# A change to a kernel

A Trainium2 kernel in raw Bass. Each change is traced through the code before it is run; then its result is given, and at the end why.

## The inputs

From the reference program:

~~~python
D_MODEL = 1024
BATCH = 1
SEQ = 256
DEPTH = 1
MEM_LEN = 256
DA_HEADS = 4
DA_QK_DIM = 64
DA_V_DIM = 2 * DA_QK_DIM
DA_QK_WIDTH = DA_HEADS * 2 * DA_QK_DIM
DA_WIDTH = DA_HEADS * DA_V_DIM
Q_BLOCK = 128
HG_HEADS = 4
HG_K = 128
HG_V = 128
HG_WIDTH = HG_HEADS * HG_K
HG_CHUNK = 64
CA_HEADS = 4
CA_DIM = 128
CA_WIDTH = CA_HEADS * CA_DIM
N_BRANCH = 3
IN_WIDTHS = (DA_QK_WIDTH, DA_QK_WIDTH, DA_WIDTH,
             HG_WIDTH, HG_WIDTH, HG_HEADS * HG_V, HG_HEADS * HG_V,
             CA_WIDTH, N_BRANCH * D_MODEL)
IN_TOTAL = sum(IN_WIDTHS)
N_EXPERTS = 16
N_GROUPS = 4
EXPERTS_PER_GROUP = N_EXPERTS // N_GROUPS
TOP_K = 2
D_EXPERT = 512
EPS = 1e-6
kernel_name = "hybrid_diffattn_hgrn2_memxattn_groupmoe"
_drawn_inputs = setup_inputs
def setup_inputs(seed: int = 0) -> dict:
    key = jax.random.key(seed)
    ks = jax.random.split(key, 20)
    f32 = jnp.float32
    D = D_MODEL
    n = lambda k, shape, s: jax.random.normal(k, shape, f32) * s
    return {
        "x": n(ks[0], (BATCH, SEQ, D), 1.0),
        "mem": n(ks[1], (BATCH, MEM_LEN, D), 1.0),
        "g_mix": 1.0 + n(ks[2], (DEPTH, D), 0.02),
        "w_in": n(ks[3], (DEPTH, D, IN_TOTAL), D ** -0.5),
        "da_lambda": n(ks[4], (DEPTH, 4, DA_QK_DIM), 0.1),
        "da_sub_g": 1.0 + n(ks[5], (DEPTH, DA_V_DIM), 0.02),
        "hg_lower_bounds": n(ks[6], (DEPTH, HG_WIDTH), 0.1),
        "hg_out_g": 1.0 + n(ks[7], (DEPTH, HG_V), 0.02),
        "g_mem": 1.0 + n(ks[8], (DEPTH, D), 0.02),
        "w_mem_kv": n(ks[9], (DEPTH, D, 2 * CA_WIDTH), D ** -0.5),
        "w_branch": n(ks[10], (DEPTH, N_BRANCH, DA_WIDTH, D), DA_WIDTH ** -0.5),
        "w_out": n(ks[11], (DEPTH, D, D), 0.5 * D ** -0.5),
        "g_ffn": 1.0 + n(ks[12], (DEPTH, D), 0.02),
        "w_router": n(ks[13], (D, N_EXPERTS), D ** -0.5),
        "router_bias": n(ks[14], (N_EXPERTS,), 0.01),
        "w_exp_gate": n(ks[15], (DEPTH, N_EXPERTS, D, D_EXPERT), D ** -0.5),
        "w_exp_up": n(ks[16], (DEPTH, N_EXPERTS, D, D_EXPERT), D ** -0.5),
        "w_exp_down": n(ks[17], (DEPTH, N_EXPERTS, D_EXPERT, D), 0.5 * D_EXPERT ** -0.5),
        "g_final": 1.0 + n(ks[18], (D,), 0.02),
    }
def setup_inputs(seed=0):
    import zlib
    import numpy as np
    out = dict(_drawn_inputs(seed))
    spreads = {}
    factors = {'da_lambda': 58.724,
     'hg_out_g': 20.341,
     'g_mem': 8.0,
     'g_final': 8.447,
     'da_sub_g': 5.471,
     'g_ffn': 3.359}
    for name, (base, spread) in spreads.items():
        noise = np.random.default_rng([zlib.crc32(name.encode()), seed]).standard_normal(out[name].shape)
        drawn = base * np.exp(spread * noise) if base else spread * noise
        out[name] = __import__('jax').numpy.asarray(drawn.astype(out[name].dtype))
    for name, factor in factors.items():
        out[name] = (out[name] * factor).astype(out[name].dtype)
    return out
~~~

## The kernel

This version passes the check below. Parts that the changes do not touch are left out, as marked.

~~~python
from contextlib import ExitStack
import concourse.bass as bass
from concourse import mybir
ALU = mybir.AluOpType
ACT = mybir.ActivationFunctionType
AX_X = mybir.AxisListType.X
F32 = mybir.dt.float32
F32R = mybir.dt.float32r
I32 = mybir.dt.int32
P = 128
SEQ = 256
TT = SEQ // P
D = 1024
KT = D // P
HEADS = 4
W = 512
WT = W // P
QK = 64
HALF = W
EPS = 1e-6
LAM_INIT = 0.2
NEG = -1.0e30
N_EXPERTS = 16
PAIRS = N_EXPERTS // 2
GROUPS = 4
SLOTS = P // 2
ROUNDS = SEQ // SLOTS
SLOT = 4096
# ... lines 29 to 35 stand in the diff
            "gate_ca0": 12, "gate_ca1": 13}
UNITS = ["hg_f", "hg_q", "hg_i", "hg_g", "da_q", "da_k", "da_v", "mv", "mk", "ca_q",
         "gate_hg0", "gate_hg1", "gate_da0", "gate_da1", "gate_ca0", "w_hg", "gate_ca1",
         "w_da", "w_ca", "w_out0", "w_out1"]
NU = len(UNITS)
TURNED = {"hg_f", "hg_q", "da_q", "da_k", "mk", "ca_q"}
BRANCH = {"w_da": 0, "w_hg": 1, "w_ca": 2}
JOBS = []
for _u in UNITS:
    JOBS += [(_u, 0), (_u, 1)] if _u in BRANCH else [(_u, 0)]
NJ = len(JOBS)
PARTS = [2 if _u in BRANCH else 4 for _u, _ in JOBS]
ACT_JOBS = [n for n, (u, _) in enumerate(JOBS) if u not in BRANCH and not u.startswith("w_out")]
GATE_AT = {"gate_hg0": 0, "gate_hg1": 1, "gate_da0": 2, "gate_da1": 3, "gate_ca0": 4, "gate_ca1": 0}
LEVELS = [0, 1, 2, 4, 8, 16, 32, 64, 128]
NL = len(LEVELS)
HG_STEPS = [[0], [1, 2], [3], [4, 5], [6], [7], [8]]
# ... lines 53 to 71 stand in the diff
        work.append(("ca_t", job - 12))
    if 11 <= job < 11 + HEADS:
        work.append(("ca_s", job - 11))
    if job == 16:
        work += [("da_y", 0), ("da_y", 1)]
# ... lines 77 to 83 stand in the diff
def schedule():
    order = []
    chunks = [(n, q) for n in range(NJ) for q in range(PARTS[n])]
    done = 0
    for n in range(NJ):
        beside = side_work(n - 1) if n else []
        share = -(-len(beside) // PARTS[n])
        early = JOBS[n][0] in BRANCH or JOBS[n][0].startswith("w_out")
        for q in range(PARTS[n]):
            order.append(("part", n, q))
            if q == PARTS[n] - 1 and early:
                order.append(("read", n, 0))
            if done + 4 < len(chunks):
                order.append(("split", *chunks[done + 4]))
            done += 1
            order += [("side", *w) for w in beside[q * share:(q + 1) * share]]
        if not early:
            order.append(("read", n, 0))
    return order
def build(nc, x_in, mem_in, g_mix, w_in, da_lambda, da_sub_g, lower, out_g, g_mem, w_mem_kv,
          w_branch, w_out, g_ffn, w_router, router_bias, w_gate, w_up, w_down, g_final, out):
    with ExitStack() as ctx:
        def sem(name):
            return ctx.enter_context(nc.semaphore(name))
        bank = [ctx.enter_context(nc.psum_tensor(f"bank{i}", [P, 512], F32)) for i in range(8)]
# ... lines 109 to 116 left out
        act_hi = at_("act_hi", 72, KT, SEQ, dt=F32R)
# ... lines 118 to 122 left out
        f_t = at_("f_t", 148, HEADS, SEQ)
        qp_t = at_("qp_t", 152, HEADS, SEQ)
        o_da = at_("o_da", 156, TT, HEADS, P)
        mv = at_("mv", 160, TT, W)
        ks_t = at_("ks_t", 164, HEADS, SEQ)
        at = at_("at", 168, 2 * HEADS, P)
        cross = at_("cross", 172, HEADS, P)
# ... lines 130 to 132 left out
        tmp = at_("tmp", 180, D)
        v_hg = at_("v_hg", 184, TT, W)
        g_hg = at_("g_hg", 188, TT, W)
# ... lines 136 to 142 left out
        sub_gain = at_("sub_gain", 204.25, P)
        hg_gain = at_("hg_gain", 204.75, P)
        small = at_("small", 205.25, 160)
        wr = at_("wr", 205.875, KT, N_EXPERTS)
        bias_r = at_("bias_r", 206.375, N_EXPERTS)
        lower_t = at_("lower_t", 206.4375, HEADS)
        ints = at_("ints", 206.5, SLOTS, dt=I32)
# ... lines 150 to 152 left out
        q_da = at_("q_da", 132, HEADS, SEQ)
        k_da = at_("k_da", 136, HEADS, SEQ)
        mem_hi = at_("mem_hi", 140, KT, SEQ, dt=F32R)
        mem_lo = at_("mem_lo", 120, KT, SEQ, dt=F32R)
        mk_t = at_("mk_t", 144, HEADS, SEQ)
        q_ca = at_("q_ca", 140, HEADS, SEQ)
        merged = at_("merged", 140, TT, D)
        o_hg = at_("o_hg", 148, TT, HEADS, P)
        p_ca_t = at_("p_ca_t", 170, TT, SEQ)
        y_hi = {b: at_(f"y{b}_hi", kib, HEADS, SEQ, dt=F32R) for b, kib in ((1, 164), (0, 188), (2, 184))}
        y_lo = {b: at_(f"y{b}_lo", kib, HEADS, SEQ, dt=F32R) for b, kib in ((1, 172), (0, 192), (2, 148))}
# ... lines 164 to 174 left out
        before = p_da_t[:, 0:P]
        ones = p_da_t[:, P:2 * P]
        slot_no = p_da_t[:, 2 * P:2 * P + SLOTS]
        falling = p_da_t[:, 3 * P - N_EXPERTS:3 * P]
        route = p_da[:, :, :].rearrange("p m s -> p (m s)")
        PAD = N_EXPERTS + 2
        note = route[:, 320:580]
        def route_buf(n, cols=N_EXPERTS):
# ... lines 183 to 190 left out
        ss_h, v_h, y_h, n_h = (small[:, i:i + 8] for i in (32, 40, 48, 56))
# ... lines 192 to 215 left out
        squares_done, normed_ready = sem("squares_done"), sem("normed_ready")
# ... lines 217 to 224 left out
        hgo_done, hgo_read, hgn_ready = sem("hgo_done"), sem("hgo_read"), sem("hgn_ready")
# ... lines 226 to 229 left out
        dao_done, dao_read, dan_ready = sem("dao_done"), sem("dao_read"), sem("dan_ready")
# ... lines 231 to 237 left out
        logits_done, logits_exp, hot_ready, rank_done, routed = (
            sem(n) for n in ("logits_done", "logits_exp", "hot_ready", "rank_done", "routed"))
# ... lines 240 to 242 left out
        gate_sig, expert_act = sem("gate_sig"), sem("expert_act")
# ... lines 244 to 246 left out
        scat_done, scat_read = sem("scat_done"), sem("scat_read")
# ... lines 248 to 284 left out
        def _(sp):
# ... lines 286 to 296 left out
            smalls = gains[1:] + [
                (sub_gain[:, :], bcast(da_sub_g[0])), (hg_gain[:, :], bcast(out_g[0])),
# ... lines 299 to 302 left out
            for dst, src in smalls:
                sp.dma_start(dst, src, allow_slow_non_contiguous=dst.shape[-1] in (HEADS, KT))\
                    .then_inc(small_loaded, 16)
            for n, u in enumerate(UNITS):
# ... lines 307 to 315 left out
                elif u in ("mk", "mv"):
                    src = w_kv_v[:, 0 if u == "mk" else 1]
                elif u in BRANCH:
# ... lines 319 to 323 left out
            def load_quad(quad, first):
                for m in range(6 * QUAD):
# ... lines 326 to 328 left out
                    if isinstance(quad, int) and quad == 0 and m < 8:
                        if m == 0:
                            sp.wait_ge(job_done, jobs_with(UNITS.index("w_hg")))
                            sp.wait_ge(day_done, 2)
                            sp.wait_ge(cao_done, HEADS)
                        elif m < 6:
# ... lines 335 to 343 left out
            sp.wait_ge(routed, 1)
            many = sp.value_load(ints[0:1, 0:1])
# ... lines 346 to 354 left out
        def _(pool):
            steps = [0]
            def then(ins):
                steps[0] += 1
                ins.then_inc(pool_step, 1)
                pool.wait_ge(pool_step, steps[0])
# ... lines 361 to 384 left out
            pool.wait_ge(dao_done, HEADS)
            then(pool.iota(ints[:, 0:SLOTS], pattern=[[1, SLOTS]], base=1, channel_multiplier=0))
            then(pool.tensor_copy(slot_no, ints[:, 0:SLOTS]))
            then(pool.iota(ints[:, 0:N_EXPERTS], pattern=[[-1, N_EXPERTS]], base=N_EXPERTS, channel_multiplier=0))
            then(pool.tensor_copy(falling, ints[:, 0:N_EXPERTS]))
# ... lines 390 to 402 left out
        def _(act):
            steps = [0]
            def then(ins):
                steps[0] += 1
                ins.then_inc(act_step, 1)
                act.wait_ge(act_step, steps[0])
# ... lines 409 to 411 left out
            def squares(src, loaded=None):
                for t in range(TT):
# ... lines 414 to 416 left out
                    act.activation(tmp[:, :], src[:, t, :], ACT.Square, accum_out=ss_x[:, t:t + 1])\
# ... lines 418 to 430 left out
            def round_turned(dst, k0, b, count, gains=None):
                act.wait_ge(turned_done, count)
                if gains is None:
                    last = act.activation(dst[:, k0:k0 + 2, :],
                                          bank[b][:, :].rearrange("p (k s) -> p k s", k=2), ACT.Copy)
                else:
                    for k in range(2):
                        last = act.activation(dst[:, k0 + k, :], bank[b][:, k * SEQ:(k + 1) * SEQ], ACT.Copy,
                                              scale=gains[:, k0 + k:k0 + k + 1])
                last.then_inc(turned_read, 1)
            def norm_tile(src, dst, n):
                act.wait_ge(root_ready, n)
                act.activation(dst[:, 0, :], src[:, 0, :], ACT.Copy, scale=y_x[:, 0:1])\
                    .then_inc(normed_ready, 1)
# ... lines 445 to 449 left out
            for b in range(4):
                round_turned(act_hi, 2 * b, b, b + 1, gain_t[0])
            split_chunk(0, 2)
            split_chunk(0, 3)
            act.wait_ge(lam_ready, 1)
            act.activation(lam_w[:, 2:4], lam_w[:, 0:2], ACT.Exp).then_inc(lam_exp, 1)
            act.activation(lb_w[:, 4:8], lb_w[:, 0:4], ACT.Exp).then_inc(lam_exp, 1)
            def halves(dst):
                return [dst[:, 0:512], dst[:, 512:1024]]
            flat = lambda b: b[:, :, :].rearrange("p a s -> p (a s)")
            copies = {"hg_i": v_hg, "da_q": q_da, "da_k": k_da, "da_v": v_da, "mk": mk_t, "mv": mv, "ca_q": q_ca}
            def read_job(n):
                u, _ = JOBS[n]
                b = [bank[2 * (n % 2)], bank[2 * (n % 2) + 1]]
                act.wait_ge(job_done, n + 1)
                last = None
                if u in copies:
                    for i, d in enumerate(halves(flat(copies[u]))):
                        last = act.activation(d, b[i][:, :], ACT.Copy)
                elif u == "hg_f":
# ... lines 470 to 478 stand in the diff
                    for i, d in enumerate(halves(tmp)):
                        last = act.activation(d, b[i][:, :], ACT.Sigmoid)
                else:
                    if u == "gate_ca1":
                        act.wait_ge(dve_read, 2)
                    for i in range(2):
                        last = act.activation(gates[:, GATE_AT[u], i, :], b[i][:, :], ACT.Sigmoid)
                last.then_inc(act_read, 1)
            for what, n, k in ORDER:
                if what == "split":
                    split_chunk(n, k)
                elif what == "read":
                    if n in ACT_JOBS:
                        read_job(n)
                    if JOBS[n][0].startswith("w_out"):
                        half = int(JOBS[n][0][-1])
                        for t in range(TT):
                            act.wait_ge(x2_ready, 2 * half + t + 1)
                            n_square[0] += 1
                            act.activation(tmp[:, 0:W], x[:, t, half * W:(half + 1) * W], ACT.Square,
                                           accum_out=ss_half[:, 2 * half + t:2 * half + t + 1])\
                                .then_inc(squares_done, 1)
                            act.wait_ge(squares_done, n_square[0])
                elif what == "side":
                    kind = n
                    if kind == "mem_squares":
                        act.wait_ge(mem_loaded, 16)
                        act.wait_ge(normed_ready, 2)
                        squares(mem)
                    if kind == "mem_norm":
                        norm_tile(mem, mem_n, 2)
                    if kind == "mem_t":
                        act.wait_ge(small_loaded, 16 * 8)
# ... lines 512 to 524 stand in the diff
                    if kind == "hg_y":
                        act.wait_ge(hgy_done, k + 1)
                        act.activation(flat(y_hi[1])[:, k * 512:(k + 1) * 512], bank[4 + 2 * k][:, :],
                                       ACT.Copy).then_inc(hgy_read, 1)
                    if kind == "da_s":
                        act.wait_ge(das_max, k + 1)
                        for m in range(2):
                            for t in range(TT):
                                c = slice(0, P) if t == 0 else slice(P, 3 * P)
                                col = 2 * m + t
                                last = act.activation(p_da[:, m, c], p_da[:, m, c], ACT.Exp,
                                                      bias=mx[:, col:col + 1], scale=QK ** -0.5,
                                                      accum_out=sm[:, col:col + 1])
                        last.then_inc(das_exp, 1)
                    if kind == "da_t":
                        act.wait_ge(dat_done, k + 1)
                        act.activation(p_da_t[:, :], bank[7][:, 0:384], ACT.Copy).then_inc(dat_read, 1)
                    if kind == "da_y":
                        act.wait_ge(day_done, k + 1)
                        act.activation(flat(y_hi[0])[:, k * 512:(k + 1) * 512], bank[4 + 2 * k][:, :],
# ... lines 545 to 560 left out
            for b in range(2):
                round_turned(x2_t, 4 + 2 * b, 6 + b, 15 + b, gain_t[2])
# ... lines 563 to 565 left out
            for t in range(TT):
                act.activation(score[:, t, :], bank[t][:, 0:N_EXPERTS], ACT.Exp,
# ... lines 568 to 599 left out
            def round_(r):
                read_pick(r * (PAIRS + 1))
                with act.Fori(0, PAIRS // QUAD) as q:
                    for j in range(QUAD):
                        pair(r, q * QUAD + j)
            round_(0)
            act.wait_ge(routed, 1)
            many = act.value_load(ints[0:1, 0:1])
            with act.If(many > SLOTS):
                with act.Fori(1, ROUNDS) as r:
                    round_(r)
# ... lines 611 to 613 left out
        def _(pe):
# ... lines 615 to 623 left out
            pe.wait_ge(normed_ready, 2)
            turn(normed, range(4), 0)
            def job_part(n, q):
# ... lines 627 to 629 left out
                if q == 0:
# ... lines 631 to 639 left out
                    if u in BRANCH and half == 0:
                        pe.wait_ge(*{0: (day_rest, 2), 1: (hgy_rest, 2), 2: (cao_rest, HEADS)}[BRANCH[u]])
# ... lines 642 to 648 left out
                x_hi, x_lo, kn = act_hi, act_lo, KT
                if u in ("mv", "mk"):
                    x_hi, x_lo = mem_hi, mem_lo
                elif u in BRANCH:
# ... lines 653 to 670 left out
            def hg_p(l):
# ... lines 672 to 678 left out
                for h in range(HEADS):
# ... lines 680 to 694 left out
            def hg_o(t):
# ... lines 696 to 698 left out
                for h in range(HEADS):
# ... lines 700 to 739 left out
            def ca_s(h):
                if h == 0:
                    pe.wait_ge(das_read, HEADS)
# ... lines 743 to 760 left out
            def ca_o(h):
                pe.wait_ge(cat_read, h + 1)
                if h == 0:
                    pe.wait_ge(dao_read, HEADS)
# ... lines 765 to 770 left out
            def turn_merge(half):
                pe.wait_ge(day_rest, 2)
                pe.wait_ge(cao_rest, HEADS)
# ... lines 774 to 794 left out
            def logits(half):
                pe.wait_ge(turned_read, 14 + 2 * half)
                for t in range(TT):
                    for k in range(4 * half, 4 * half + 4):
                        last = pe.matmul(bank[t][:, 0:N_EXPERTS],
                                         x2_t[:, k, t * P:(t + 1) * P], wr[:, k, :],
                                         start=(k == 0), stop=(k == KT - 1))
                if half == 1:
                    last.then_inc(logits_done, 1)
            for what, n, k in ORDER:
                if what == "part":
                    job_part(n, k)
                elif what == "side":
                    kind = n
                    if kind == "mem_t":
                        pe.wait_ge(normed_ready, 4)
                        turn(mem_n, range(4, 8), 4)
                    elif kind == "turn_merge":
                        turn_merge(k)
                    elif kind == "x2_t":
                        turn_x2(0)
                    elif kind == "logits":
                        logits(0)
                    elif kind == "hg_p":
                        hg_p(k)
                    elif kind == "hg_o":
# ... lines 821 to 827 stand in the diff
                        turn_heads(o_hg, k, 4 + 2 * k, hgy_done)
                    elif kind == "da_s":
                        da_s(k)
                    elif kind == "da_t":
                        da_t(k)
                    elif kind == "da_o":
# ... lines 834 to 840 stand in the diff
                        turn_heads(o_da, k, 4 + 2 * k, day_done)
                    elif kind == "ca_s":
                        ca_s(k)
                    elif kind == "ca_t":
                        ca_t(k)
                    elif kind == "ca_o":
                        ca_o(k)
            turn_x2(1)
            logits(1)
            fill(FILL)
            pe.wait_ge(hot_ready, 1)
            pe.wait_ge(consts_made, 3)
            rk = [bank[1][:, 0:N_EXPERTS], bank[1][:, N_EXPERTS:2 * N_EXPERTS], bank[0][:, 0:N_EXPERTS]]
            pe.matmul(rk[0], before, hot[:, 0, :], start=True, stop=True)
            pe.matmul(rk[1], before, hot[:, 1, :], start=True, stop=False)
            pe.matmul(rk[1], ones, hot[:, 0, :], start=False, stop=True).then_inc(rank_done, 1)
            pe.matmul(rk[2], ones, hot[:, 0, :], start=True, stop=False)
            pe.matmul(rk[2], ones, hot[:, 1, :], start=False, stop=True).then_inc(rank_done, 1)
            def pick(g):
# ... lines 860 to 869 left out
            def expert_mm(b, lhs, kind, quad, j, cols=slice(0, W)):
                kn = KT if kind < 2 else WT
                ws = []
                for e in range(2):
# ... lines 874 to 876 left out
                    ws.append(slot[s][:, :].rearrange("p (k n) -> p k n", k=kn))
# ... lines 878 to 882 left out
            def pair(r, q, j):
# ... lines 884 to 888 left out
                pe.wait_ge(scat_read, i * 4 + 1)
# ... lines 890 to 893 left out
                pe.wait_ge(expert_act, i + 1)
# ... lines 895 to 899 left out
                pe.wait_ge(expert_act, i + 2)
# ... lines 901 to 913 left out
                for t in range(TT):
                    for c in range(2):
# ... lines 916 to 918 left out
                        if n >= 1:
                            pe.wait_ge(scat_read, i * 4 + n)
# ... lines 921 to 923 left out
            def round_(r):
                pick(r * (PAIRS + 1))
                with pe.Fori(0, PAIRS // QUAD) as q:
                    for j in range(QUAD):
                        pair(r, q, j)
            fill(1)
            pe.wait_ge(xn_ready, 2)
            round_(0)
            pe.wait_ge(routed, 1)
            many = pe.value_load(ints[0:1, 0:1])
            with pe.If(many > SLOTS):
                with pe.Fori(1, ROUNDS) as r:
                    round_(r)
        @block.vector
        def _(dve):
            steps = [0]
            def then(ins):
                steps[0] += 1
                ins.then_inc(dve_step, 1)
                dve.wait_ge(dve_step, steps[0])
            def flat(b):
                return b[:, :, :].rearrange("p a s -> p (a s)")
            def root(ss, v, y, n, width, ready=None):
                then(dve.tensor_scalar(v, ss, 1.0 / width, EPS, ALU.mult, ALU.add))
                then(dve.tensor_scalar(y.bitcast(I32), v.bitcast(I32), 1, None, ALU.logical_shift_right))
                then(dve.tensor_scalar(y.bitcast(I32), y.bitcast(I32), -1.0, float(0x5f3759df), ALU.mult,
                                       ALU.add))
                for i in range(3):
                    then(dve.tensor_tensor(n, y, y, ALU.mult))
                    then(dve.scalar_tensor_tensor(n, n, -0.5, v, ALU.mult, ALU.mult))
                    then(dve.scalar_tensor_tensor(y, n, 1.5, y, ALU.add, ALU.mult))
                if ready is not None:
                    dve.engine_nop().then_inc(ready, 1)
            def norm_tile(src, dst, n):
                dve.wait_ge(squares_done, n)
                root(ss_x, v_x, y_x, n_x, D, root_ready)
                dve.tensor_scalar(dst[:, 1, :], src[:, 1, :], y_x[:, 1:2], None, ALU.mult)\
                    .then_inc(normed_ready, 1)
            def rest_turned(hi, lo, k0, b, count, gains=None):
                dve.wait_ge(turned_read, count)
                if gains is None:
# ... lines 965 to 979 left out
            for b in range(4):
                rest_turned(act_hi, act_lo, 2 * b, b, b + 1, gain_t[0])
# ... lines 982 to 986 left out
            then(dve.tensor_reduce(lam_w[:, 0:2], prod, AX_X, ALU.add))
# ... lines 988 to 990 left out
            then(dve.tensor_scalar(lam_c, lam_w[:, 4:5], LAM_INIT, None, ALU.add))
# ... lines 992 to 995 left out
            then(dve.tensor_scalar(lb_w[:, 4:8], lb_w[:, 0:4], -1.0, 1.0, ALU.mult, ALU.add))
            def pairs(buf, m):
                return flat(buf).rearrange("p (b r j) -> p b r j", r=2, j=m)
            def double(m, source, target):
                n = HEADS * SEQ // (2 * m)
# ... lines 1001 to 1006 left out
            def job_work(n):
                u, half = JOBS[n]
                b = [bank[2 * (n % 2)], bank[2 * (n % 2) + 1]]
                if u in BRANCH:
# ... lines 1011 to 1015 left out
                    for t in range(TT):
                        if name == "hg":
                            last = dve.tensor_tensor(merged[:, t, cols], b[t][:, :], gate[:, t, :], ALU.mult)
                        else:
                            last = dve.tensor_tensor(tmp[:, t * 512:(t + 1) * 512], b[t][:, :], gate[:, t, :],
# ... lines 1021 to 1023 left out
                    if name != "hg":
                        last = dve.tensor_tensor(merged[:, :, cols], merged[:, :, cols],
                                                 tmp[:, :].rearrange("p (t w) -> p t w", t=TT), ALU.add)
                        last.then_inc(merged_ready, 1)
                        dve.wait_ge(merged_ready, 2 * ["da", "ca"].index(name) + half + 1)
                elif u.startswith("w_out"):
                    dve.wait_ge(job_done, n + 1)
                    cols = slice(int(u[-1]) * HALF, (int(u[-1]) + 1) * HALF)
                    for t in range(TT):
                        dve.tensor_tensor(x[:, t, cols], x[:, t, cols], b[t][:, :], ALU.add)\
                            .then_inc(x2_ready, 1)
                else:
                    done = ACT_JOBS.index(n) + 1
                    if u == "hg_f":
                        dve.wait_ge(act_read, done)
                        for h in range(HEADS):
                            last = dve.tensor_scalar(f_t[:, h, :], f_t[:, h, :], lb_w[:, 4 + h:5 + h],
                                                     lb_w[:, h:h + 1], ALU.mult, ALU.add)
                        then(last)
                        then(dve.tensor_scalar(flat(ks_t), flat(f_t), -1.0, 1.0, ALU.mult, ALU.add))
                    elif u == "hg_q":
                        dve.wait_ge(act_read, done)
                        last = dve.tensor_tensor(flat(qp_t), flat(qp_t), tmp[:, :], ALU.mult)
                        last.then_inc(raw_free, 1)
                        dve.wait_ge(raw_free, 1)
                        dve.engine_nop().then_inc(hg_ready, 1)
                    elif u == "hg_g":
                        dve.wait_ge(act_read, done)
                        then(dve.tensor_tensor(flat(g_hg), flat(g_hg), tmp[:, :], ALU.mult))
# ... lines 1053 to 1071 stand in the diff
            def side(kind, k):
                if kind == "mem_norm":
                    dve.wait_ge(normed_ready, 2)
                    norm_tile(mem, mem_n, 4)
                elif kind == "mem_t":
                    for b in range(4):
                        rest_turned(mem_hi, mem_lo, 2 * b, 4 + b, 5 + b, gain_t[1])
                elif kind == "hg_p":
                    m = LEVELS[k]
                    dve.wait_ge(hgp_done, k + 1)
                    if m == 0:
                        dve.wait_ge(consts_made, 2)
                        for i in range(2):
                            dve.tensor_tensor(at[:, 4 * i:4 * i + 4, :],
                                              bank[4 + i][:, :].rearrange("p (a t) -> p a t", a=4),
                                              ident[:, :].unsqueeze(1).to_broadcast([P, 4, P]), ALU.mult)\
                                .then_inc(hgp_read, 1)
                        then(dve.tensor_tensor(flat(qp_t), flat(qp_t), flat(f_t), ALU.mult))
                    elif m == 128:
                        dve.tensor_copy(flat(cross), bank[4][:, :]).then_inc(hgp_read, 1)
                        return
                    else:
                        mask = masks[:, (k - 1) * 64:k * 64].unsqueeze(1).to_broadcast([P, 8, 64])
                        dve.tensor_tensor(pm[:, :].rearrange("p (a c) -> p a c", a=8),
                                          bank[4][:, :].rearrange("p (a c) -> p a c", a=8), mask, ALU.mult)\
                            .then_inc(hgp_read, 1)
                        dve.wait_ge(hgp_read, k + 2)
                        double(m, totals[m], totals[2 * m])
                    dve.engine_nop().then_inc(hg_ready, 1)
                    if m > 0:
                        right = at[:, :, :].rearrange("p a (b r j) -> p (a b) r j", r=2, j=m)[:, :, 1, :]
                        then(dve.tensor_tensor(right, right, pm[:, :].rearrange("p (b j) -> p b j", j=m),
                                               ALU.add))
                elif kind == "hg_o":
# ... lines 1106 to 1114 stand in the diff
                        dve.wait_ge(dat_done, k)
                    slope = 2.0 ** (-8.0 * (k + 1) / HEADS)
                    for m in range(2):
                        last = dve.scalar_tensor_tensor(p_da[:, m, :], distance[:, :], slope / QK ** -0.5,
                                                        bank[5 + m][:, 0:3 * P], ALU.mult, ALU.add)
                    last.then_inc(das_read, 1)
                    dve.wait_ge(das_read, k + 1)
                    for m in range(2):
                        for t in range(TT):
                            c = slice(0, P) if t == 0 else slice(P, 3 * P)
                            last = dve.reduce_max(mx[:, 2 * m + t:2 * m + t + 1], p_da[:, m, c], AX_X)
                    then(last)
                    dve.tensor_scalar(mx[:, 0:4], mx[:, 0:4], -QK ** -0.5, None, ALU.mult).then_inc(das_max, 1)
                    dve.wait_ge(das_exp, k + 1)
                    then(dve.reciprocal(sm[:, 4:8], sm[:, 0:4]))
                    then(dve.tensor_scalar(sm[:, 6:8], sm[:, 6:8], nlam_c, None, ALU.mult))
                    for t in range(TT):
                        c = slice(0, P) if t == 0 else slice(P, 3 * P)
                        last = dve.tensor_scalar(p_da[:, 0, c], p_da[:, 0, c], sm[:, 4 + t:5 + t], None,
                                                 ALU.mult)
                    then(last)
                    for t in range(TT):
                        c = slice(0, P) if t == 0 else slice(P, 3 * P)
                        last = dve.scalar_tensor_tensor(p_da[:, 0, c], p_da[:, 1, c], sm[:, 6 + t:7 + t],
                                                        p_da[:, 0, c], ALU.mult, ALU.add)
                    last.then_inc(das_ready, 1)
                elif kind == "da_o":
# ... lines 1142 to 1150 stand in the diff
                elif kind in ("hg_y", "da_y"):
                    hg = kind == "hg_y"
                    dve.wait_ge(hgy_read if hg else day_read, k + 1)
                    rest_of_y(int(hg), slice(k * 512, (k + 1) * 512), bank[4 + 2 * k][:, :])\
                        .then_inc(hgy_rest if hg else day_rest, 1)
                elif kind == "ca_o":
                    dve.wait_ge(cao_read, k + 1)
                    rest_of_y(2, slice(k * SEQ, (k + 1) * SEQ), bank[7][:, 0:SEQ]).then_inc(cao_rest, 1)
                elif kind == "ca_s":
                    dve.wait_ge(cas_done, k + 1)
                    then(dve.tensor_reduce(mxc[:, 0:2], bank[5][:, :].rearrange("p (t s) -> p t s", t=TT),
                                           AX_X, ALU.max))
                    dve.tensor_scalar(mxc[:, 0:2], mxc[:, 0:2], -P ** -0.5, None, ALU.mult).then_inc(cas_max, 1)
                    dve.wait_ge(cas_exp, k + 1)
                    then(dve.reciprocal(smc[:, 2:4], smc[:, 0:2]))
                    for t in range(TT):
                        last = dve.tensor_scalar(p_ca[:, t, :], p_ca[:, t, :], smc[:, 2 + t:3 + t], None,
                                                 ALU.mult)
                    last.then_inc(cas_ready, 1)
            for what, n, k in ORDER:
                if what == "split" and chunk_no(n, k) % 2 == 1:
                    split_rest(dve, n, k)
                elif what == "read":
                    job_work(n)
                elif what == "side":
                    side(n, k)
            dve.wait_ge(squares_done, 8)
            then(dve.tensor_tensor(ss_x, ss_half[:, 0:2], ss_half[:, 2:4], ALU.add))
            root(ss_x, v_x, y_x, n_x, D)
            dve.tensor_scalar(nscale, y_x, -1.0, None, ALU.mult).then_inc(root_ready, 1)
            def first_max(src, width, dst):
                top = note[:, 128:130]
                then(dve.tensor_reduce(top, src, AX_X, ALU.max))
# ... lines 1184 to 1187 left out
                then(dve.tensor_reduce(top, dst, AX_X, ALU.max))
                then(dve.tensor_tensor(dst, dst, top.unsqueeze(2).to_broadcast([P, TT, width]), ALU.is_equal))
            dve.wait_ge(logits_exp, 2)
            then(dve.tensor_scalar(score, score, 1.0, None, ALU.add))
            then(dve.reciprocal(score, score))
            then(dve.tensor_tensor(sel, score, bias_r[:, :].unsqueeze(1).to_broadcast([P, TT, N_EXPERTS]),
                                   ALU.add))
            sel_g = sel.rearrange("p t (g e) -> p t g e", g=GROUPS)
            duo = note[:, 0:TT * GROUPS * 6].rearrange("p (t g c) -> p t g c", t=TT, g=GROUPS)
            dve.tensor_tensor(duo[:, :, :, 0:3], sel_g[:, :, :, 0:3], sel_g[:, :, :, 1:4], ALU.add)
            dve.tensor_tensor(duo[:, :, :, 3:5], sel_g[:, :, :, 0:2], sel_g[:, :, :, 2:4], ALU.add)
            then(dve.tensor_tensor(duo[:, :, :, 5:6], sel_g[:, :, :, 0:1], sel_g[:, :, :, 3:4], ALU.add))
            grp = note[:, 64:64 + TT * GROUPS].rearrange("p (t g) -> p t g", t=TT)
            chosen = note[:, 80:80 + TT * GROUPS].rearrange("p (t g) -> p t g", t=TT)
            bar = note[:, 96:96 + TT * GROUPS].rearrange("p (t g) -> p t g", t=TT)
            then(dve.tensor_reduce(grp, duo, AX_X, ALU.max))
            first_max(grp, GROUPS, chosen)
            then(dve.tensor_scalar(bar, chosen, -NEG, NEG, ALU.mult, ALU.add))
            wide = [P, TT, GROUPS, N_EXPERTS // GROUPS]
            msel_g = msel.rearrange("p t (g e) -> p t g e", g=GROUPS)
            then(dve.tensor_tensor(msel_g, sel_g, chosen.unsqueeze(3).to_broadcast(wide), ALU.mult))
            then(dve.tensor_tensor(msel_g, msel_g, bar.unsqueeze(3).to_broadcast(wide), ALU.add))
            first_max(msel, N_EXPERTS, hot1)
            then(dve.scalar_tensor_tensor(msel, hot1, 2.0 * NEG, msel, ALU.mult, ALU.add))
            first_max(msel, N_EXPERTS, eq)
            dve.tensor_tensor(hot, hot1, eq, ALU.add).then_inc(hot_ready, 1)
            dve.wait_ge(hot_ready, 1)
            then(dve.tensor_tensor(comb, score, hot, ALU.mult))
            both = note[:, 128:130]
            then(dve.tensor_reduce(both, comb, AX_X, ALU.add))
            then(dve.reciprocal(both, both))
            then(dve.tensor_tensor(comb, comb, both.unsqueeze(2).to_broadcast([P, TT, N_EXPERTS]), ALU.mult))
# ... lines 1220 to 1230 stand in the diff
                c_v = hot_c.rearrange("p t (e s) -> p t e s", e=2)
                cols = bass.ds(p * 2, 2)
                if picked_before is not None:
                    dve.wait_ge(pick_done, picked_before)
                    dve.wait_ge(hotc_ready, g)
                dve.tensor_tensor(s_v, slot_no.unsqueeze(1).unsqueeze(1).to_broadcast(shape),
                                  slot_of_p[:, :, cols].unsqueeze(3).to_broadcast(shape), ALU.is_equal)\
                    .then_inc(hots_ready, 1)
                dve.wait_ge(hots_ready, g + 1)
                if turned_before is not None:
                    dve.wait_ge(ct_done, turned_before)
                dve.tensor_tensor(c_v, s_v, comb_p[:, :, cols].unsqueeze(3).to_broadcast(shape), ALU.mult)\
                    .then_inc(hotc_ready, 1)
            def pair(r, p):
                i = r * PAIRS + p
                g = r * (PAIRS + 1) + p
                stage(g + 1, p + 1, g * 2 + 2, i + 1)
                dve.wait_ge(gate_sig, i + 1)
                dve.tensor_tensor(sig[:, :], bank[0][:, :], sig[:, :], ALU.mult).then_inc(silu_ready, 1)
                dve.wait_ge(silu_ready, i + 1)
                dve.wait_ge(unit_done, i * 6 + 4)
                dve.tensor_tensor(act_s[:, :], bank[1][:, :], sig[:, :], ALU.mult).then_inc(expert_act, 1)
                for t in range(TT):
                    for c in range(2):
                        cols = slice(c * 512, (c + 1) * 512)
                        dve.wait_ge(scat_done, i * 4 + (2 * t + c + 1))
                        dve.tensor_tensor(x[:, t, cols], x[:, t, cols], bank[4 + c][:, :], ALU.add)\
                            .then_inc(scat_read, 1)
            def round_(r):
# ... lines 1260 to 1271 stand in the diff
                    dve.wait_ge(shifted, r)
                    round_(r)
            dve.wait_ge(scat_read, 4 * PAIRS + 1)
            dve.engine_nop().then_inc(residual_ready, 1)
            dve.wait_ge(squares_done, 10)
            root(ss_x, v_x, y_x, n_x, D)
            dve.wait_ge(gfin_loaded, 16)
            for t in range(TT):
                dve.scalar_tensor_tensor(merged[:, t, :], x[:, t, :], y_x[:, t:t + 1], gain[:, :],
                                         ALU.mult, ALU.mult).then_inc(out_ready, 1)
_INS = ["x", "mem", "g_mix", "w_in", "da_lambda", "da_sub_g", "hg_lower_bounds", "hg_out_g", "g_mem",
        "w_mem_kv", "w_branch", "w_out", "g_ffn", "w_router", "router_bias", "w_exp_gate", "w_exp_up",
        "w_exp_down", "g_final"]
_LAYER = {"w_in", "w_mem_kv", "w_branch", "w_out", "w_exp_gate", "w_exp_up", "w_exp_down"}
def kernel(**inputs):
    import numpy as _np
    import concourse.bacc as _bacc
    from concourse import mybir as _mybir
    from concourse.bass_utils import run_bass_kernel_spmd as _run
    nc = _bacc.Bacc("TRN2", target_bir_lowering=False, num_devices=1)
    arrays, args = {}, []
    for name in _INS:
# ... lines 1294 to 1297 left out
        args.append(nc.dram_tensor(f"in_{name}_dram", a.shape, _mybir.dt.from_np(a.dtype), kind="ExternalInput").ap())
    args.append(nc.dram_tensor("out_dram", (1, SEQ, D), F32, kind="ExternalOutput").ap())
# ... lines 1300 to 1302 left out
~~~

## The check

Each version is built for the chip and then run in the instruction-level simulator with its race detector on. The run must end, and the outputs must be finite and agree with the reference within bounds. A version can fail by a data race, a semaphore race, a deadlock, NaN or inf, wrong values, a read of memory that it has not written, or a refusal by the build. The simulator fills memory that was never written with NaN and refuses most reads of bytes that still belong to an earlier tile. The race detector takes semaphore waits and drains, with what follows from them, as order. Queue order serves between TensorE's matmuls and transposes, except in the row-tile case below; on another engine it does not order a compute instruction's write after an earlier compute instruction's read, whatever the distance. It also counts as data races, when nothing orders them, two engines on one PSUM bank and 32-partition quadrant, reads included; two matmuls from different row tiles of one tiling mode into one bank and quadrant; and two Pool instructions in which different Q7 cores both read or both write the same 16 partitions, the cores being counted from each operand's start partition. A wait on an engine's compute instruction covers its earlier compute instructions. Most reads of SBUF or PSUM bytes last written under another tensor's name are refused, padding included.

## Change 1, to the kernel above

~~~diff
--- before.py
+++ after.py
@@ -29,7 +29,7 @@
 RING = 4
 CHUNK = SLOT // 4
 E_SLOTS = [5, 1, 2, 4, 3, 0, 6, 7]
-FILL = 6
+FILL = 5
 QUAD = 4
 IN_BLOCK = {"hg_f": 4, "hg_q": 3, "hg_i": 5, "hg_g": 6, "da_q": 0, "da_k": 1, "da_v": 2,
             "ca_q": 7, "gate_da0": 8, "gate_da1": 9, "gate_hg0": 10, "gate_hg1": 11,
@@ -53,19 +53,29 @@
 def side_work(job):
     work = []
     if job == 0:
-        work += [("mem_squares", 0), ("mem_norm", 0), ("mem_t", 0)]
+        work.append(("mem_squares", 0))
+    if job == 1:
+        work.append(("mem_norm", 0))
+    if job == 2:
+        work.append(("mem_t", 0))
     if 2 <= job <= 8:
         work += [("hg_p", level) for level in HG_STEPS[job - 2]]
     if job in (9, 10):
         work.append(("hg_o", job - 9))
+    if job == 10:
+        work += [("hg_n", 0), ("hg_n", 1)]
     if job == 11:
-        work += [("hg_y", 0), ("hg_y", 1)]
+        work += [("hg_n", 2), ("hg_n", 3), ("hg_y", 0), ("hg_y", 1)]
     if 8 <= job < 8 + HEADS:
         work.append(("da_o", job - 8))
     if 6 <= job < 6 + HEADS:
         work.append(("da_s", job - 6))
     if 7 <= job < 7 + HEADS:
         work.append(("da_t", job - 7))
+    if job == 12:
+        work += [("da_n", 0), ("da_n", 1), ("da_n", 2)]
+    if job == 13:
+        work += [("da_n", 3)]
     if 13 <= job < 13 + HEADS:
         work.append(("ca_o", job - 13))
     if 12 <= job < 12 + HEADS:
@@ -77,7 +87,7 @@
     if JOBS[job] == ("w_ca", 0):
         work.append(("turn_merge", 0))
     if JOBS[job] == ("w_ca", 1):
-        work += [("nothing", 0), ("turn_merge", 1)]
+        work.append(("turn_merge", 1))
     if JOBS[job][0] == "w_out0":
         work += [("x2_t", 0), ("logits", 0)]
     return work
@@ -470,9 +480,7 @@
                     for i, d in enumerate(halves(flat(f_t))):
                         last = act.activation(d, b[i][:, :], ACT.Sigmoid)
                 elif u in ("hg_q", "hg_g"):
-                    if u == "hg_q":
-                        act.wait_ge(normed_ready, 4)
-                    else:
+                    if u == "hg_g":
                         act.wait_ge(raw_free, 1)
                     for i, d in enumerate(halves(flat(qp_t if u == "hg_q" else g_hg))):
                         act.activation(d, b[i][:, :], ACT.Copy)
@@ -512,13 +520,13 @@
                         for b in range(4):
                             round_turned(mem_hi, 2 * b, 4 + b, 5 + b, gain_t[1])
                     if kind == "turn_merge":
+                        for b in (2 * k, 2 * k + 1):
+                            round_turned(act_hi, 2 * b, 4 + b, 9 + b)
                         if k == 1:
                             act.wait_ge(job_done, JOBS.index(("w_ca", 1)) + 1)
                             act.wait_ge(dao_done, HEADS)
                             act.dma_start(gain[:, :], bcast(g_ffn[0])).then_inc(gffn_loaded, 16)
                             act.activation(warm, warm, ACT.Exp)
-                        for b in (2 * k, 2 * k + 1):
-                            round_turned(act_hi, 2 * b, 4 + b, 9 + b)
                     if kind == "x2_t":
                         for b in range(2):
                             round_turned(x2_t, 2 * b, 4 + b, 13 + b, gain_t[2])
@@ -821,7 +829,7 @@
                         hg_o(k)
                     elif kind == "hg_y":
                         if k == 0:
-                            pe.wait_ge(hgn_ready, 1)
+                            pe.wait_ge(hgn_ready, TT)
                             pe.wait_ge(hgo_read, 2)
                         else:
                             pe.wait_ge(das_read, HEADS)
@@ -834,7 +842,7 @@
                         da_o(k)
                     elif kind == "da_y":
                         if k == 0:
-                            pe.wait_ge(dan_ready, 1)
+                            pe.wait_ge(dan_ready, TT)
                             pe.wait_ge(hgy_rest, 1)
                         else:
                             pe.wait_ge(cat_read, HEADS)
@@ -1053,19 +1061,23 @@
                         g8 = flat(g_hg).rearrange("p (a v) -> p a v", v=P)
                         then(dve.tensor_tensor(g8, g8, hg_gain[:, :].unsqueeze(1).to_broadcast([P, 8, P]),
                                                ALU.mult))
-            def head_norm(o, gain_of):
+            def head_norm(step, o, gain_of):
                 fo = o.rearrange("p t h v -> p (t h v)")
-                then(dve.tensor_tensor(tmp[:, :], fo, fo, ALU.mult))
-                then(dve.tensor_reduce(ss_h, tmp[:, :].rearrange("p (a v) -> p a v", v=P), AX_X, ALU.add))
-                root(ss_h, v_h, y_h, n_h, P)
-                if gain_of is None:
-                    then(dve.tensor_scalar(y_h, y_h, 1.0 - LAM_INIT, None, ALU.mult))
-                for t in range(TT):
-                    for h in range(HEADS):
-                        c = t * HEADS + h
-                        g = sub_gain[:, :] if gain_of is None else gain_of[:, t, h * P:(h + 1) * P]
-                        last = dve.scalar_tensor_tensor(o[:, t, h, :], o[:, t, h, :], y_h[:, c:c + 1], g,
-                                                        ALU.mult, ALU.mult)
+                if step == 0:
+                    then(dve.tensor_tensor(tmp[:, :], fo, fo, ALU.mult))
+                    then(dve.tensor_reduce(ss_h, tmp[:, :].rearrange("p (a v) -> p a v", v=P), AX_X, ALU.add))
+                    return None
+                if step == 1:
+                    root(ss_h, v_h, y_h, n_h, P)
+                    if gain_of is None:
+                        then(dve.tensor_scalar(y_h, y_h, 1.0 - LAM_INIT, None, ALU.mult))
+                    return None
+                t = step - 2
+                for h in range(HEADS):
+                    c = t * HEADS + h
+                    g = sub_gain[:, :] if gain_of is None else gain_of[:, t, h * P:(h + 1) * P]
+                    last = dve.scalar_tensor_tensor(o[:, t, h, :], o[:, t, h, :], y_h[:, c:c + 1], g,
+                                                    ALU.mult, ALU.mult)
                 return last
             totals = {1: flat(f_t), 2: tot[:, :], 4: flat(cross), 8: tot[:, :], 16: flat(cross),
                       32: tot[:, :], 64: flat(cross), 128: tot[:, :]}
@@ -1106,9 +1118,12 @@
                     dve.wait_ge(hgo_done, k + 1)
                     dve.tensor_copy(o_hg[:, k].rearrange("p h v -> p (h v)"), bank[4][:, :])\
                         .then_inc(hgo_read, 1)
-                    if k == 1:
+                elif kind == "hg_n":
+                    if k == 0:
                         dve.wait_ge(hgo_read, 2)
-                        head_norm(o_hg, g_hg).then_inc(hgn_ready, 1)
+                    last = head_norm(k, o_hg, g_hg)
+                    if last is not None:
+                        last.then_inc(hgn_ready, 1)
                 elif kind == "da_s":
                     dve.wait_ge(das_done, k + 1)
                     if k >= 1:
@@ -1142,9 +1157,12 @@
                     dve.wait_ge(dao_done, k + 1)
                     dve.tensor_copy(o_da[:, :, k, :], bank[7][:, 0:SEQ].rearrange("p (t v) -> p t v", t=TT))\
                         .then_inc(dao_read, 1)
-                    if k == HEADS - 1:
+                elif kind == "da_n":
+                    if k == 0:
                         dve.wait_ge(dao_read, HEADS)
-                        head_norm(o_da[:, :, :, :], None).then_inc(dan_ready, 1)
+                    last = head_norm(k, o_da, None)
+                    if last is not None:
+                        last.then_inc(dan_ready, 1)
                 elif kind == "turn_merge":
                     for b in (2 * k, 2 * k + 1):
                         rest_turned(act_hi, act_lo, 2 * b, 4 + b, 9 + b)
@@ -1220,11 +1238,6 @@
             dve.wait_ge(rank_done, 1)
             rank = bank[1][:, 0:TT * N_EXPERTS].rearrange("p (t e) -> p t e", t=TT)
             then(dve.scalar_tensor_tensor(slot_of, rank, 1.0, hot, ALU.add, ALU.mult))
-            dve.wait_ge(rank_done, 2)
-            then(dve.reduce_max(note[:, 130:131], bank[0][:, 0:N_EXPERTS], AX_X))
-            dve.tensor_copy(ints[:, 0:1], note[:, 130:131]).then_inc(routed, 1)
-            dve.engine_nop().then_inc(expert_act, 1)
-            dve.engine_nop().then_inc(scat_read, 1)
             def stage(g, p, picked_before, turned_before):
                 shape = [P, TT, 2, SLOTS]
                 s_v = hot_s.rearrange("p t (e s) -> p t e s", e=2)
@@ -1260,12 +1273,18 @@
                 later = not (isinstance(r, int) and r == 0)
                 g0 = r * (PAIRS + 1)
                 stage(g0, 0, g0 * 2 if later else None, r * PAIRS if later else None)
+                if not later:
+                    dve.wait_ge(rank_done, 2)
+                    then(dve.reduce_max(note[:, 130:131], bank[0][:, 0:N_EXPERTS], AX_X))
+                    dve.tensor_copy(ints[:, 0:1], note[:, 130:131]).then_inc(routed, 1)
+                    dve.engine_nop().then_inc(expert_act, 1)
+                    dve.engine_nop().then_inc(scat_read, 1)
                 with dve.Fori(0, PAIRS // QUAD) as q:
                     for j in range(QUAD):
                         pair(r, q * QUAD + j)
+            round_(0)
             dve.wait_ge(routed, 1)
             many = dve.value_load(ints[0:1, 0:1])
-            round_(0)
             with dve.If(many > SLOTS):
                 with dve.Fori(1, ROUNDS) as r:
                     dve.tensor_scalar(slot_of, slot_of, -float(SLOTS), None, ALU.add).then_inc(shifted, 1)
~~~

### Trace

1. Hunks in order.
 - `FILL` goes from 6 to 5.
 - `side_work`: `mem_norm` moves to job 1 and `mem_t` to job 2. New kinds `hg_n` 0..3 sit at jobs 10 and 11, `da_n` 0..3 at jobs 12 and 13. The `"nothing"` entry goes.
 - ACT `hg_q` read loses `wait_ge(normed_ready, 4)`, before writes of `qp_t` and `tmp`.
 - ACT `turn_merge`: the rounding comes before the gain DMA and the `warm` Exp.
 - PE waits on `hgn_ready` and `dan_ready` become `TT`.
 - `head_norm` is cut into steps over `tmp`, `ss_h`, `y_h`, `o_hg` and `o_da`.
 - DVE routing: the `rank_done` 2 read of bank 0, `routed`, and the two nops move behind `stage(0)`. `value_load` moves behind `round_(0)`.

2. `FILL`. `fill(FILL)` runs on PE before the rank matmuls, and no printed wait counts its matmuls. The body of `fill` is left out. One call fewer changes no printed count.

3. Order of the memory path. Work of `side_work(n-1)` lies beside job n, and a read that is not early follows all four parts.
 - Before: beside job 1 the shares were `mem_squares`, `mem_norm`, `mem_t`, then `read 1` (`hg_q`).
 - After: job 1 has `mem_squares`, then `read 1`. Job 2 starts with `mem_norm`, then `read 2` (`hg_i`). Job 3 has `mem_t`, then `hg_p` 0.
 Had the removed wait stayed, ACT would stand at `normed_ready` 4 before issuing its own increment from `norm_tile(mem, ...)`. So the deletion matches the new order and removes that deadlock.

4. What did the wait protect? `read 1` writes `qp_t` (152 to 156 KiB) and `tmp` (180 to 184).
 - For `tmp`: `squares(mem)` writes it on ACT. In the printed `w_out` case each square is followed by `act.wait_ge(squares_done, n_square[0])`. The end of `squares` is left out. Both accesses are ACT writes of the same named buffer, and the squares' values in `tmp` are not used.
 - For `qp_t`: the question is whether `mem` or `mem_n` lies at 152. Their `at_` lines are left out. `mem` cannot share with `f_t` or `ks_t`, written after job 0. A home at 132 to 140 is free until `da_q` is read at job 4, but the printed text fixes nothing. In the before version `mem_t` had already passed PE's `normed_ready` 4 by way of `turned_done`, so the wait was redundant there and does not prove an overlap. This stays open as a risk. An overlap would be a read of bytes under another tensor's name.

5. Later reads before the turn. `read 2` writes `v_hg` at 184 before `mem_t` has read `mem_n`. Again the unseen address of `mem_n` decides. `mem_hi` (140 to 148) and `mem_lo` (120 to 128) are written beside job 3. `q_da` and `k_da` at 132 to 140 come later, and `mv` and `mk` are jobs 7 and 8, so the producers precede their consumers.

6. Banks 4 to 7. `mem_t` turns into banks 4 to 7, then `hg_p(0)` writes banks 4 and 5. Before, the DVE increment of `hg_ready` in the `hg_q` work came after `rest_turned(mem...)`; now it comes before. Is another wait present in `hg_p`? Lines 672 to 678 are left out, so the release of banks 4 and 5 cannot be shown. A second open point.

7. Counts of the memory path. x gives `normed_ready` 2, and ACT waits for 2 before `squares(mem)`. `squares_done` reaches 4, then DVE runs `root` and `root_ready` reaches 2. Both tiles are written, `normed_ready` is 4, and PE turns to `turned_done` 5..8. Each producer precedes its wait in ORDER, so no cycle.

8. `hg_n`. Beside job 11: `hg_o` 1, `hg_n` 0, `hg_n` 1, `da_o` 2, `da_t` 3, share 2. Step 0 waits `hgo_read` 2, writes `tmp` under `then` and reduces under `then`. Step 1 leaves `y_h`, each instruction under `then`. Beside job 12, steps 2 and 3 scale t = 0 and t = 1, each incrementing `hgn_ready`: total 2. PE `hg_y` 0 waits `TT` = 2. Could anything overwrite `y_h` (`small` 48..55) in between? The DVE side work there is `da_o` 2, a copy to `o_da`; its position does not touch `small`. `g_hg` at 188 is overwritten by `y_hi[0]` only at job 16's `da_y`, which follows PE's waits.

9. `da_n`. Steps 0, 1, 2 lie beside job 13, step 3 beside job 14; `da_y` lies beside job 17. Step 0 waits `dao_read` 4, reached by `da_o` 3 beside job 12. `dan_ready` ends at 2, matching PE's `TT`. `tmp` was last read by the `hg_n` reduction, under `then`. `ca_s` 1 and 2 may lie between steps 1 and 3, writing `mxc` and `smc`; their slices are left out, while `y_h` has its own printed slice. For step 3, `step - 2` = 1, so columns 4..7. `o_da` passed bare is a tensor with `rearrange`, the same form `o_hg` already took. Steps 0 and 1 return None and are tested before `then_inc`.

10. `turn_merge` 1. It now follows part 0 of `w_out0` instead of part 1, still after `read` of job 21 that completes `merged_ready` 4. ACT waits `turned_done` 11 and 12, PE's own work at the same place in ORDER. The gain DMA keeps `job_done` and `dao_done` before it. `side("nothing")` had no handler, so nothing goes with it.

11. Routing. `stage(0, 0, None, None)` reads `slot_of`, finished under `then` after `rank_done` 1, then raises `hots_ready` and `hotc_ready`. PE may now start `pick(0)` while DVE reads bank 0 for `reduce_max`. Can PE write bank 0 that early? The gate result is in bank 0. `pair` waits `scat_read, i * 4 + 1`, value 1 for i = 0, and `expert_act` 1; both come from nops placed after the `then` of that bank 0 read. The banks of `pick` and the lines before the `scat_read` wait are left out. The bank 1 rank read was closed by `then`.

12. Semaphores there. `expert_act` is 1 before pair 0, then 2 after it; the `scat_read` total still meets `4 * PAIRS + 1`. For r in the `Fori`, `later` is true and the block is not repeated. `routed` is raised inside `round_(0)` before the loop, so SP, ACT, PE and DVE can load `ints`. `note[:, 130:131]` is outside the printed slices used by `stage`.

13. Weighing. No printed line shows a failure, and all counts and orders agree. The riskiest new access is the `hg_q` write of `qp_t` ahead of the `mem` norm, with the banks 4 and 5 hand-over next; their deciding addresses and waits are unseen. `normed_ready` and `turned_done` close the data order, and the `scat_read` nop covers bank 0. The forecast is a narrow pass; should it fail, a stale-name read or a race is likeliest.

Verdict before the run: it passes the check (chance of passing: 60 in 100).

### Result

The version passed the check.

## Why change 1 passed

A near version deadlocked:

~~~text
DeadlockException: Deadlock detected!
simulate(): machine quiescent with 23 timeline(s) still parked — deadlock:
  core 0 I-155: parked on SemWait { wait: SyncWait { sync_type: semaphore, id: 138, ant_name: Some("job_done"), wait_mode: sem_ge_imm, wait_value: Some(4), wait_reg: None }, receive_overhead_ns: 0 }
  core 0 I-1682: parked on SemWait { wait: SyncWait { sync_type: semaphore, id: 139, ant_name: Some("act_read"), wait_mode: sem_ge_imm, wait_value: Some(2), wait_reg: None }, receive_overhead_ns: 12 }
[cut]
~~~

From that version to this one:

~~~diff
--- before.py
+++ after.py
@@ -481,7 +481,5 @@
                         last = act.activation(d, b[i][:, :], ACT.Sigmoid)
                 elif u in ("hg_q", "hg_g"):
-                    if u == "hg_q":
-                        act.wait_ge(normed_ready, 4)
-                    else:
+                    if u == "hg_g":
                         act.wait_ge(raw_free, 1)
                     for i, d in enumerate(halves(flat(qp_t if u == "hg_q" else g_hg))):
~~~

The place most easily broken is ACT's read of `hg_q`, job 1. `schedule()` puts `side_work(n - 1)` beside job n. So `if job == 1:` with `("mem_norm", 0)` now falls beside job 2, after ACT's read of job 1. Normalising `x` brings `normed_ready` to 2. The other two increments come from the `mem` norm: one from ACT's own `norm_tile`, one from DVE's.

The near version kept `act.wait_ge(normed_ready, 4)` before that read, so ACT waited at 4 for an increment that its own later instruction makes. DVE could not help either, since its `hg_q` work waits for `act_read` 2 before it reaches `mem_norm`. The count stays at 2.

The message shows `act_read` parked at 2, which fits ACT stopping after one read. The engine of the parked instruction is not named. `job_done` parked at 4 is likely a knock-on; its owner is not printed, and the `normed_ready` wait is not in the uncut part.

The version here has only `if u == "hg_g":` before `raw_free`, so read 1 proceeds. PE's `pe.wait_ge(normed_ready, 4)` in `mem_t` still guards the turn of `mem_n`. The rule comes from the code: one queue cannot pass a wait that needs its own later instruction.

The trace in hindsight. Step 3 decided it: it derived the near version's deadlock before the run.

Step 2 is false in "One call fewer": `fill(FILL)` is still called once, with 5 instead of 6. Step 9 is false in "`ca_s` 1 and 2 may lie between steps 1 and 3": beside job 14 `da_n` 3 comes first, so only `ca_s` 1 lies between.

Steps 4, 5 and 6 rested on left-out addresses and `hg_p` waits. The pass settles for the checker that `qp_t`, `v_hg` and banks 4 and 5 are handed over without a fault; the lines that do so stay unprinted. Steps 2 and 11 also rested on left-out code, the body of `fill` and the banks of `pick`. Nothing here was run on a chip.

To carry over. When a side task is moved later in a shared schedule, compare each wait on its semaphore with the task's new place on every engine's queue. A wait that now precedes an increment of the same engine that its count needs deadlocks, and after removing it check what else guards the data.
